# A change to a kernel

A Trainium2 kernel in raw Bass. Each change is traced through the code before it is run; then its result is given, and at the end why.

## The inputs

From the reference program:

~~~python
D_MODEL = 1024
BATCH = 1
SEQ = 1024
DEPTH = 1
D_MIX = D_MODEL
C_CONV = D_MIX // 2
V_HEAD = 64
N_HEADS = (D_MIX - C_CONV) // V_HEAD
QK_NOPE = 64
QK_ROPE = 32
QK_HEAD = QK_NOPE + QK_ROPE
Q_LORA = D_MODEL // 4
KV_LORA = D_MODEL // 8
CONV_K = 31
CONV_PAD = CONV_K // 2
D_FF = 256 * ((8 * D_MODEL // 3 + 255) // 256)
N_MOD = 9
W_IN_COLS = 2 * C_CONV + Q_LORA + KV_LORA + QK_ROPE
ROPE_THETA = 10000.0
Q_BLOCK = 128
EPS = 1e-6
kernel_name = "hybrid_conv_mla_macaron_adaln_encoder"
_drawn_inputs = setup_inputs
def setup_inputs(seed: int = 0) -> dict:
    key = jax.random.key(seed)
    ks = jax.random.split(key, 24)
    def w(k, shape, fan_in):
        return jax.random.normal(k, shape, jnp.float32) * (fan_in ** -0.5)
    def gain(k, shape):
        return 1.0 + 0.01 * jax.random.normal(k, shape, jnp.float32)
    def bias(k, shape):
        return 0.01 * jax.random.normal(k, shape, jnp.float32)
    L = DEPTH
    return {
        "x": jax.random.normal(ks[0], (BATCH, SEQ, D_MODEL), jnp.float32),
        "c": jax.random.normal(ks[1], (BATCH, D_MODEL), jnp.float32),
        "positions": jnp.broadcast_to(jnp.arange(SEQ, dtype=jnp.int32), (BATCH, SEQ)),
        "w_ada": w(ks[2], (L, D_MODEL, N_MOD * D_MODEL), D_MODEL),
        "b_ada": bias(ks[3], (L, N_MOD * D_MODEL)),
        "ffn1_wg": w(ks[4], (L, D_MODEL, D_FF), D_MODEL),
        "ffn1_wu": w(ks[5], (L, D_MODEL, D_FF), D_MODEL),
        "ffn1_wd": w(ks[6], (L, D_FF, D_MODEL), D_FF),
        "w_in": w(ks[7], (L, D_MODEL, W_IN_COLS), D_MODEL),
        "g_q_lat": gain(ks[8], (L, Q_LORA)),
        "g_kv_lat": gain(ks[9], (L, KV_LORA)),
        "w_q_up": w(ks[10], (L, Q_LORA, N_HEADS * QK_HEAD), Q_LORA),
        "w_kv_up": w(ks[11], (L, KV_LORA, N_HEADS * (QK_NOPE + V_HEAD)), KV_LORA),
        "g_q_head": gain(ks[12], (L, QK_HEAD)),
        "g_k_head": gain(ks[13], (L, QK_HEAD)),
        "conv_w": w(ks[14], (L, CONV_K, 1, C_CONV), CONV_K),
        "conv_b": bias(ks[15], (L, C_CONV)),
        "g_conv_ln": gain(ks[16], (L, C_CONV)),
        "b_conv_ln": bias(ks[17], (L, C_CONV)),
        "w_out": w(ks[18], (L, D_MIX, D_MODEL), D_MIX),
        "ffn2_wg": w(ks[19], (L, D_MODEL, D_FF), D_MODEL),
        "ffn2_wu": w(ks[20], (L, D_MODEL, D_FF), D_MODEL),
        "ffn2_wd": w(ks[21], (L, D_FF, D_MODEL), D_FF),
        "g_final": gain(ks[22], (L, D_MODEL)),
    }
def setup_inputs(seed=0):
    import zlib
    import numpy as np
    out = dict(_drawn_inputs(seed))
    spreads = {}
    factors = {'b_ada': 4.855,
     'g_q_lat': 8.0,
     'g_kv_lat': 8.0,
     'g_q_head': 8.0,
     'g_k_head': 8.0,
     'conv_b': 8.0,
     'g_conv_ln': 8.0,
     'b_conv_ln': 8.0,
     'g_final': 5.628}
    for name, (base, spread) in spreads.items():
        noise = np.random.default_rng([zlib.crc32(name.encode()), seed]).standard_normal(out[name].shape)
        drawn = base * np.exp(spread * noise) if base else spread * noise
        out[name] = __import__('jax').numpy.asarray(drawn.astype(out[name].dtype))
    for name, factor in factors.items():
        out[name] = (out[name] * factor).astype(out[name].dtype)
    return out
~~~

## The kernel

This version passes the check below. Parts that the changes do not touch are left out, as marked.

~~~python
from contextlib import ExitStack
import numpy as np
import concourse.bass as bass
from concourse import mybir
from concourse.alu_op_type import AluOpType as ALU
ACT = mybir.ActivationFunctionType
AX_X = mybir.AxisListType.X
F32 = mybir.dt.float32
F32R = mybir.dt.float32r
I32 = mybir.dt.int32
P = 128
HALF = 512
EPS = 1e-6
HI, LO = 0, 1
PASSES = ((HI, HI), (HI, LO), (LO, HI))
def build(nc, A, out):
    D = A["x"].shape[2]
    S = A["x"].shape[1]
    FF = A["ffn1_wg"].shape[2]
    KC = D // P
    NT = S // P
    NH = S // HALF
    THALF = NT // NH
# ... lines 24 to 26 left out
    CH = A["conv_b"].shape[1]
    CONV_K = A["conv_w"].shape[1]
    QL, KVL = A["g_q_lat"].shape[1], A["g_kv_lat"].shape[1]
    QK = A["g_q_head"].shape[1]
    NHD = A["w_q_up"].shape[2] // QK
    VH = (D - CH) // NHD
    NOPE = A["w_kv_up"].shape[2] // NHD - VH
# ... lines 34 to 39 left out
    ada_d = A["w_ada"][0].rearrange("(k p) n -> p k n", p=P)
# ... lines 41 to 50 left out
    with ExitStack() as ctx:
        def sem(name):
            return ctx.enter_context(nc.semaphore(name))
        def region(size, *variants):
            made = []
            for v in variants:
                with ExitStack() as inner:
                    used = 0
                    for name, shape, dt in v:
                        used += int(np.prod(shape[1:])) * 4
                        made.append(inner.enter_context(nc.sbuf_tensor(name, shape, dt)))
                    assert used <= size, (v, used, size)
            ctx.enter_context(nc.sbuf_tensor(f"region_{made[0].name}", [P, size // 4], F32))
            return made
        def sb(name, shape, dt=F32):
            return ctx.enter_context(nc.sbuf_tensor(name, shape, dt))
        KB = 1024
        ident = sb("ident", [P, P])
        ones = sb("ones", [P, P])
        CC = CH // P
# ... lines 71 to 79 left out
        zstat = sb("zstat", [P, 6 * NT])
# ... lines 81 to 83 left out
        NZ = W_IN_L // 2
        ACW = S + CONV_K + 1
        HC = KC // 2
        FORM = [P, 2, HC, HALF]
        H, T1, T4, ac, wq, kr, cs, cw, grot, rqk, _ac2, prod = region(
            32 * KB, [("H", [P, NT, D], F32)],
            [("T1", FORM, F32R), ("T4", FORM, F32R)],
            [("ac", [P, CC, ACW], F32), ("wq", [P, 2, QL // P, NHD * QK], F32R), ("kr", [P, NT, ROPE], F32),
# ... lines 92 to 103 stand in the diff
        X = (xh, xl)
        W1, ring, PX, PW, E0, E1, sq, rt = region(
            32 * KB, [("W1", [P, CPG, 2, 2, KC, P], F32R)],
            [("ring", [P, 8, 2, HC, P], F32R)],
            [("PX", [P, 2, 2, 2, HALF], F32R), ("PW", [P, 2, 2, 2, HALF], F32R)],
            [("E0", [P, NT, HALF], F32), ("E1", [P, NT, HALF], F32)],
# ... lines 110 to 125 stand in the diff
            [("rawt", [P, 12, HALF], F32)],
            [("_g4", [P, KC, GW], F32), ("late", [P, 4, HALF], F32)],
            [("_v16", [P, 4 * KB], F32), ("vec", [NV, P], F32)],
            [("wqr", [P, QL // P, 1024], F32), ("_u2", [P, KC, GW], F32), ("latb", [P, KC, NZ], F32)],
            [("_g3", [P, KC, GW], F32), ("_u3", [P, KC, GW], F32), ("wkv", [P, 2, NHD * 2 * NOPE], F32R)],
            [("slot", [P, 2, NT, QK], F32), ("qs", [P, NT, 2 * NHD], F32), ("_s2", [P, 384], F32), ("att", [P, CC, S], F32)],
            [("wor", [P, 2, D], F32)])
# ... lines 133 to 140 stand in the diff
             ("posc", [P, NT], F32)],
            [("zz", [P, NT, QL + KVL], F32)],
            [("pp", [P, 2, S], F32), ("gm_row", [P, D], F32)])
        tmp = sb("tmp", [P, 2, HALF])
        ps = ctx.enter_context(nc.psum_tensor("ps", [P, 8, HALF], F32))
# ... lines 146 to 153 left out
        ada01_in = [[sem(f"ada_block{st}_in{half}") for half in range(2)] for st in range(3)]
        first_step, first_sum, first_col = sem("first_step"), sem("first_sum"), sem("first_col")
# ... lines 156 to 166 left out
        sumsq, mean_sq, rms_inv, scaled = sem("sumsq"), sem("mean_sq"), sem("rms_inv"), sem("scaled")
# ... lines 168 to 207 left out
        def ffn_sems(n):
            base = {what: n * (many + IN_GLU.get(what, 0)) for what, many in IN_A_FFN.items()}
            g = counts(ffn_sem, base)
            def of(*names):
# ... lines 212 to 220 left out
            g.row_half, = of("row_half")
            g.hid = nc.dram_tensor(f"ffn{n}_hidden", (7, GROUPS, P, HALF), F32).ap()
            return g
# ... lines 224 to 229 stand in the diff
        gfin = XS[:, THALF + 2]
        fs = [ffn_sems(0), ffn_sems(1)]
# ... lines 232 to 242 left out
        up_scaled, up_hi, up_lo, up_mm, up_out = (sem(n) for n in ("up_scaled", "up_hi", "up_lo", "up_mm", "up_out"))
        qk_sq, kn_out, qk_sum_t, qk_sum, qk_mean, qk_rstd, rope = (sem(n) for n in (
# ... lines 245 to 248 left out
        slot_q, slot_k, k_ones = sem("slot_q"), sem("slot_k"), sem("k_ones")
        qk_turned, qk_hi, qk_lo = sem("qk_turned"), sem("qk_hi"), sem("qk_lo")
# ... lines 251 to 254 left out
        wo_in, wo_scaled, wo_hi, wo_lo = [sem("wo_in0"), sem("wo_in1")], sem("wo_scaled"), sem("wo_hi"), sem("wo_lo")
# ... lines 256 to 262 left out
        def act_hi_gu(e, f, g, c, gate_free, ms=(0, 1)):
# ... lines 264 to 281 left out
        def pe_gateup(e, f, n, g, first=False, after={}, ahead=KC, x_at=x_old, bank_free=None):
# ... lines 283 to 312 left out
        def dve_hidden(e, f, s):
            e.wait_ge(*f.silu(s + 1))
            c, h = FIRST_STEPS[s]
            to = tmp[:, s % 2] if s < 2 else HID[:, 2 * c + h]
# ... lines 317 to 699 left out
        def pe_down(e, f, after_step, after_tile):
# ... lines 701 to 706 left out
            for t in range(THALF):
# ... lines 708 to 710 left out
                    mm = pe_step(e, f, n, t)
# ... lines 712 to 718 stand in the diff
                .then_inc(sumsq, 1)
        def act_scale_row(e, n, t):
            e.wait_ge(rms_inv, n.tiles + t + 1)
            e.activation(n.rows(t), H[:, t], ACT.Copy, scale=stat[:, 2 * NT + t:2 * NT + t + 1]).then_inc(scaled, 1)
        def act_norm(e, n, shift, scale, ready, before_unit, before_rows, before_second=None):
# ... lines 724 to 799 left out
        def act_modulate(e, n, shift, scale, u):
# ... lines 801 to 804 left out
            e.activation(modulated_at(n, u), ps[:, n.banks[h][i % len(n.banks[h])]], ACT.Identity,
                         bias=modc[:, shift * KC + kc:shift * KC + kc + 1],
                         scale=modc[:, scale * KC + kc:scale * KC + kc + 1]).then_inc(modulated, 1)
# ... lines 808 to 822 left out
        def dve_ada_piece(e, v, kc, src=None):
# ... lines 824 to 826 left out
            if kc == 0:
# ... lines 828 to 833 left out
                e.tensor_scalar(ada_acc[:], src, silu_c[:, kc:kc + 1], None, ALU.mult).then_inc(ada_step, 1)
# ... lines 835 to 841 left out
        def acc_of(st):
            return ada_raw[:, st % 2, 0:2 * P * len(BLOCK_KC[st])]
# ... lines 844 to 851 stand in the diff
                    e.wait_ge(first_sum, st - 1)
                ins = e.tensor_scalar(acc, x, silu_c[:, 0:1], None, ALU.mult)
            else:
                e.wait_ge(first_step, n)
# ... lines 856 to 858 left out
            else:
                ins.then_inc(first_step, 1)
        def pe_block_sum(e, st):
            if st < BLOCKS - 1:
                e.wait_ge(first_step, (st + 1) * KC)
            else:
                e.wait_ge(ada_step, 2 * KC)
            for v in range(2):
                for j, kc in enumerate(BLOCK_KC[st]):
                    at = (v * len(BLOCK_KC[st]) + j) * P
# ... lines 869 to 874 left out
        def dve_block_column(e, st):
            if st < BLOCKS - 1:
                e.wait_ge(first_sum, st + 1)
            else:
                e.wait_ge(acc_used, 2)
            kcs = slice(BLOCK_KC[st][0], BLOCK_KC[st][-1] + 1)
            of_block = [x[:, 0:2 * KC].rearrange("p (v k) -> p v k", k=KC)[:, :, kcs] for x in (modc, ps[:, MISC], vect)]
            ins = e.tensor_tensor(*of_block, ALU.add)
            if st < BLOCKS - 1:
                ins.then_inc(first_col, 1)
            else:
                ins.then_inc(mod_ok, 2)
# ... lines 887 to 894 left out
        def dve_ada_half(e, v, h):
            e.wait_ge(acc_used, v * 2 + (h - 1))
            part = ada_acc[:, h * HALF:(h + 1) * HALF].rearrange("p (k j) -> p k j", j=P)
# ... lines 898 to 905 left out
        def dve_gate1_row(e, h):
            e.wait_ge(acc_used, 2 * G1 + h - 1)
            half = grow[:, h * HALF:(h + 1) * HALF]
# ... lines 909 to 1029 left out
        def dve_lo_x(e, n, u):
            h, i, kc = n.place(u)
            e.wait_ge(x_hi, n.units + u + 1)
            e.tensor_tensor(x_form(h, kc, LO), modulated_at(n, u), x_form(h, kc, HI).bitcast(F32), ALU.subtract).then_inc(x_lo, 1)
        def act_start(e, f, n):
            def square(t):
                e.wait_ge(x_in[t], 16)
                act_square(e, n, t)
            def weights(c, m):
                e.wait_ge(*(f.g_in, f.u_in)[m](16))
                e.activation(W1[:, c, m, HI], (rawg, rawu)[m][:, :, c * P:(c + 1) * P], ACT.Copy).then_inc(f.gu_hi.sem, 1)
# ... lines 1041 to 1047 left out
            def block(st):
                if st < BLOCKS - 1:
                    e.wait_ge(first_col, st + 1)
# ... lines 1051 to 1065 stand in the diff
            block(2)
            square(6)
            square(7)
# ... lines 1069 to 1082 left out
        def dve_start(e, f, n):
            def weights(m, c):
                e.wait_ge(*f.gu_hi(CPG * m + c + 1))
                e.tensor_tensor(W1[:, c, m, LO], (rawg, rawu)[m][:, :, c * P:(c + 1) * P], W1[:, c, m, HI].bitcast(F32),
                                ALU.subtract).then_inc(f.gu_lo.sem, 1)
            def steps(st, a, b):
                for c in range(a, b):
                    dve_block_step(e, st, c)
            def scale_row(t):
                e.wait_ge(rms_inv, n.tiles + t + 1)
# ... lines 1093 to 1111 stand in the diff
            for u in BLOCK_KC[1]:
                dve_lo_x(e, n, u)
            steps(2, 4, KC)
# ... lines 1115 to 1146 left out
        def pe_start(e, f, n):
# ... lines 1148 to 1172 left out
            for kc in range(2, KC):
# ... lines 1174 to 1177 left out
                for c in range(CPG):
                    for m in range(2):
# ... lines 1180 to 1186 stand in the diff
            for c in range(CPG):
                for i in range(KC):
# ... lines 1189 to 1305 left out
        TURNS = NHD // 2
        AUG = QK + 1
        def at(i, m):
            return (i + m // NU, m % NU)
# ... lines 1310 to 1329 left out
        def pe_max_row(e, i, m, first=False):
            i, m = at(i, m)
            e.wait_ge(s_max, i * 16 + (m * 4 + 4))
# ... lines 1333 to 1339 stand in the diff
                mm = e.matmul(ps[0:1, MISC, p * P:(p + 1) * P], negmax[:, m % 2, p:p + 1], ident[:], start=True, stop=True)
            mm.then_inc(m_row, 1)
# ... lines 1342 to 1344 left out
        def act_max_hi(e, i, m):
            i, m = at(i, m)
            e.wait_ge(m_row, i * 4 + (m + 1))
            e.activation(max_place(m, HI), ps[0:1, MISC], ACT.Copy).then_inc(m_hi, 1)
        def dve_max_lo(e, i, m):
            i, m = at(i, m)
            e.wait_ge(m_hi, i * 4 + (m + 1))
            e.tensor_tensor(max_place(m, LO), ps[0:1, MISC], max_place(m, HI).bitcast(F32), ALU.subtract).then_inc(m_lo, 1)
# ... lines 1353 to 1387 left out
        def dve_pv_recip(e, i, m, third):
            if third == 0:
                e.wait_ge(pv_copied, i * 4 + m)
            a, b = ((0, 192), (192, 352), (352, HALF))[third]
            e.reciprocal(grow[0:VH, HALF + a:HALF + b], grow[VH:2 * VH, a:b]).then_inc(pv_rec, 1)
        def dve_pv_scale(e, i, m):
            hp, h = (m - 1) % NU // NH, (m - 1) % NH
            chunk = i if m >= 1 else i - 1
            e.wait_ge(pv_rec, i * 12 + 3 * m)
            dst = att[hp * VH:(hp + 1) * VH, bass.ds(chunk, 1), h * HALF:(h + 1) * HALF].rearrange("p a q -> p (a q)")
            e.tensor_tensor(dst, grow[0:VH, 0:HALF], grow[0:VH, HALF:D], ALU.mult).then_inc(pv_out, 1)
        def act_v(e, i, hp, first=False):
# ... lines 1400 to 1408 left out
        def pe_turn_head(e, i, hp, n, first=False):
# ... lines 1410 to 1422 left out
        def act_head_unit(e, i, hp, n, first=False):
# ... lines 1424 to 1428 left out
        def dve_head_unit(e, i, hp, n, first=False):
            u, bank = head_unit(n, first)
            hp_, m, tok = head_place(hp, u)
            e.wait_ge(qk_hi, i * 8 + (hp * 4 + n + 1))
# ... lines 1433 to 1439 stand in the diff
            e.wait_ge(qk_sum, t + 1)
            e.tensor_scalar(qs[:, t], qs[:, t], 1.0 / QK, EPS, ALU.mult, ALU.add).then_inc(qk_mean, 1)
            e.wait_ge(qk_mean, t + 1)
            r, ms, power = (of_heads(x, slice(t, t + 1), *heads)
                            for x in (rqk, qs, mhalf[:].unsqueeze(1).broadcast_to([P, NT, 2 * NHD])))
# ... lines 1445 to 1451 stand in the diff
        def inv_rms(hd, m, tiles):
            return rqk[:, tiles].rearrange("p t (m h) -> p t m h", m=2)[:, :, m, bass.ds(hd, 1)]
        def pool_slot_k(e, hd, tiles, r):
            n = tiles.stop - tiles.start
            e.tensor_tensor(slot[:, 1, tiles, 0:NOPE], kn[:, tiles, bass.ds(hd, 1), :].rearrange("p t a d -> p t (a d)"),
                            r.broadcast_to([P, n, NOPE]), ALU.mult)
            return e.tensor_tensor(slot[:, 1, tiles, NOPE:QK], kr[:, tiles], r.broadcast_to([P, n, ROPE]), ALU.mult)
        def pool_slot_q(e, hd, tiles, r):
            n = tiles.stop - tiles.start
            return e.tensor_tensor(slot[:, 0, tiles], qn[:, tiles, bass.ds(hd, 1), :].rearrange("p t a d -> p t (a d)"),
                                   r.broadcast_to([P, n, QK]), ALU.mult)
        def pool_first_slots(e):
# ... lines 1464 to 1473 stand in the diff
            tiles = slice(0, NT)
            e.wait_ge(qk_turned, 3 if isinstance(hd, int) and hd == 1 else hd * 4 - 2)
            pool_slot_k(e, hd, tiles, inv_rms(hd, 1, tiles)).then_inc(slot_k, 1)
            e.wait_ge(qk_turned, hd * 4)
            pool_slot_q(e, hd, tiles, inv_rms(hd, 0, tiles)).then_inc(slot_q, 1)
        CT = TURNS - 1
        TT = (CONV_K - 1) // CT
# ... lines 1481 to 1484 left out
        def act_prod(e, i, n, first):
# ... lines 1486 to 1488 left out
            e.activation(prod[:, n % 2], ac[:, c, bass.ds(i * TT + k, S)], ACT.Copy,
                         scale=cw[:, c, bass.ds(i * TT + k, 1)]).then_inc(prod_ok, 1)
# ... lines 1491 to 1541 left out
        def dve_ln_var(e):
            e.wait_ge(ln_mm, 3)
            e.tensor_scalar(stat[:, 0:NT], ps[:, MISC, 0:NT], 1.0 / CH, 1e-5, ALU.mult, ALU.add).then_inc(ln_dve, 1)
        def dve_ln_diag(e):
            e.wait_ge(ln_pool, 7)
            e.tensor_tensor(pp[:, 1].rearrange("p (k j) -> p k j", k=NT), ident[:].unsqueeze(1).broadcast_to([P, NT, P]),
                            stat[:, NT:2 * NT].unsqueeze(2).broadcast_to([P, NT, P]), ALU.mult).then_inc(ln_dve, 1)
        def pe_ln_rstd(e):
            e.wait_ge(ln_dve, 2)
            e.wait_ge(s_max, 4 * NU * TURNS)
            for h in range(2):
                mm = e.matmul(ps[:, h], ones[:], pp[:, 1, h * HALF:(h + 1) * HALF], start=True, stop=True)
            mm.then_inc(ln_mm, 1)
# ... lines 1555 to 1558 left out
        def act_ln_swish(e):
            for c in range(CC):
# ... lines 1561 to 1567 stand in the diff
        def act_wo_hi(e, c):
            e.wait_ge(wo_scaled, c + 1)
            if c == 0:
                e.wait_ge(slot_k, NHD + 1)
            if c == 5:
                e.wait_ge(v_ok, NHD)
            if c == 7:
                e.wait_ge(pv_mm, 2 * NHD)
            e.activation(wo[:, c, HI], wor[:, c % 2], ACT.Copy).then_inc(wo_hi, 1)
        def dve_wo_lo(e, c):
            e.wait_ge(wo_hi, c + 1)
            e.tensor_tensor(wo[:, c, LO], wor[:, c % 2], wo[:, c, HI].bitcast(F32), ALU.subtract).then_inc(wo_lo, 1)
# ... lines 1580 to 1589 left out
        def mix_src(part, t):
            return (cv, att)[part][:, :, t * P:(t + 1) * P]
        MB = 3
# ... lines 1593 to 1606 stand in the diff
            e.wait_ge(consts, 1)
            for a, to, n in ((A["c"], V_C, KC), (A["b_ada"], V_BADA, N_MOD * KC)):
# ... lines 1609 to 1621 stand in the diff
                if n == 6 * GROUPS + 4:
                    e.wait_ge(*fs[0].cut_lo(2 * 6 * GROUPS))
# ... lines 1624 to 1632 left out
            e.dma_start(lata[:], win_d[:, :, 2 * CH:2 * CH + NZ]).then_inc(lat_in[0], 16)
            e.dma_start(cwr[0:CONV_K, :], A["conv_w"][0].rearrange("k a c -> k (a c)")).then_inc(small_in, 16)
            e.dma_start(posr[:], A["positions"].rearrange("a (t q) -> (a t) q", q=P)).then_inc(small_in, 16)
# ... lines 1636 to 1651 left out
            for n in range(2):
                half = slice(n * THALF, (n + 1) * THALF)
# ... lines 1654 to 1676 left out
        def _(e):
# ... lines 1678 to 1683 left out
            e.memset(ones[:], 1.0).then_inc(consts, 1)
# ... lines 1685 to 1689 left out
            e.wait_ge(scaled, ns[1].tiles + NT)
# ... lines 1691 to 1697 left out
            e.tensor_scalar(zstat[:, 2 * NT:3 * NT], zstat[:, 0:NT], 1.0 / QL, EPS, ALU.mult, ALU.add)
            e.tensor_scalar(zstat[:, 3 * NT:4 * NT], zstat[:, NT:2 * NT], 1.0 / KVL, EPS, ALU.mult, ALU.add)\
                .then_inc(z_rstd, 1)
# ... lines 1701 to 1708 stand in the diff
                    pool_slots(e, i + 1, m // NH)
                if not last:
# ... lines 1711 to 1715 left out
            pool_pair_sums(e, ((pp[:, 0], cv[:, 0], cv[:, 1]), (pp[:, 1], cv[:, 2], cv[:, 3]), (pp[:, 0], pp[:, 0], pp[:, 1])), 0)
            for c in range(3):
                pool_wo_scale(e, c)
# ... lines 1719 to 1729 stand in the diff
            pool_rstd(e, FINAL)
        @block.scalar
        def _(e):
# ... lines 1733 to 1735 left out
            for a, to, n in rows:
                e.dma_start(vec[to:to + n, :], a.rearrange("a (r q) -> (a r) q", q=P)).then_inc(small_in, 16)
            for m, g in enumerate(("g_q_head", "g_k_head")):
                e.dma_start(gains[0:NOPE, m:m + 1], A[g][:, 0:NOPE].rearrange("a d -> d a")).then_inc(small_in, 16)
# ... lines 1740 to 1820 left out
            for v in range(6):
                e.wait_ge(z_turned, v + 1)
                c, h = divmod(v, 2)
                e.activation(CZ[HI][:, c, h * HALF:(h + 1) * HALF], ps[:, 4 + v % 3], ACT.Copy).then_inc(z_hi, 1)
            sigmoid(5)
            e.wait_ge(up_scaled, QL // P)
            e.activation(wq[:, HI], wqr[:, :, 0:NHD * QK], ACT.Copy).then_inc(up_hi, 1)
            e.wait_ge(up_scaled, QL // P + 1)
            e.activation(wkv[:, HI], wkr, ACT.Copy).then_inc(up_hi, 1)
# ... lines 1830 to 1832 left out
            e.wait_ge(*U.mul(8))
# ... lines 1834 to 1859 stand in the diff
                for p in range(THALF):
                    if p == 0 and not (first and m < 2):
                        act_pv_copy(e, *at(i, m - 1))
                    if m % NH == 0 and not (last and m // NH == 1):
# ... lines 1864 to 1883 stand in the diff
            def weights_between(u):
# ... lines 1885 to 1913 left out
        def _(e):
# ... lines 1915 to 1957 left out
            for b in range(2):
                glu(b)
                e.wait_ge(wl_hi, b + 1)
                part = slice(b * NZ, (b + 1) * NZ)
# ... lines 1962 to 1968 left out
            RH = ROPE // 2
# ... lines 1970 to 1972 left out
            for h in range(2):
                part = slice(h * RH, (h + 1) * RH)
# ... lines 1975 to 2032 left out
            part = [rt[:, 2, n].rearrange("p h d -> p (h d)")[:, 0:NT * RH].rearrange("p (t d) -> p t d", t=NT) for n in range(4)]
# ... lines 2034 to 2038 left out
            def rotate_q(t, stage):
                rot = qn[:, t, :, NOPE:QK]
                pair = rot.rearrange("p h (s d) -> p h s d", s=2)
                by = [c[:, t:t + 1].unsqueeze(2).broadcast_to([P, NHD, 2, RH]) for c in (cos, sin)]
                to = [rt[:, 2 * n:2 * n + 2, t].rearrange("p s h d -> p h s d") for n in range(2)]
                if stage == 0:
                    e.tensor_tensor(rot, rot, grot[:, 0:1].broadcast_to([P, NHD, ROPE]), ALU.mult).then_inc(rot_step, 1)
                elif stage == 1:
                    e.wait_ge(rot_step, 3 * t + 1)
                    for n in range(2):
                        e.tensor_tensor(to[n], pair, by[n], ALU.mult).then_inc(rot_step, 1)
                else:
                    e.wait_ge(rot_step, 3 * t + 3)
                    e.tensor_tensor(pair[:, :, 0], to[0][:, :, 0], to[1][:, :, 1], ALU.subtract)
                    e.tensor_tensor(pair[:, :, 1], to[0][:, :, 1], to[1][:, :, 0], ALU.add).then_inc(rope, 1)
            for t in range(NT):
                e.wait_ge(qk_sq, 2 * t + 1)
                sl = sq[:, t % 2]
# ... lines 2057 to 2063 stand in the diff
                if t < NT - 1:
                    rotate_q(t, 2)
# ... lines 2066 to 2083 stand in the diff
                    if not (last and m == NU - 1):
                        dve_max(e, i, m + 1, p)
                    if m % NH == 0:
                        if not (last and m // NH == 1):
# ... lines 2088 to 2107 stand in the diff
                if t == 0 and part == 0:
                    e.wait_ge(ln_act, 2 * CC)
                    e.wait_ge(s_mm, 4 * NU * TURNS)
                if t == 0 and part == 1:
                    e.wait_ge(pv_out, NU * TURNS)
# ... lines 2113 to 2115 left out
                e.tensor_copy(dst, mix_src(part, t)).then_inc(mix_hi, 1)
                e.wait_ge(mix_hi, 2 * t + part + 1)
# ... lines 2118 to 2129 stand in the diff
            cut_mix(0, 1)
            dve_wo_lo(e, KC - 1)
# ... lines 2132 to 2167 left out
        def _(e):
# ... lines 2169 to 2243 left out
            e.wait_ge(up_out, 2 * NT - 2)
            pe_turn_head(e, 0, 0, 0, True)
            pe_turn_head(e, 0, 0, 1, True)
            e.wait_ge(up_out, 2 * NT)
# ... lines 2248 to 2252 left out
            e.wait_ge(k_ones, 3)
            def unit(i, m, first, last):
                for p in range(THALF):
                    if m % NH == 0 and not (last and m // NH == 1):
# ... lines 2257 to 2273 stand in the diff
                t, h = divmod(m, 2)
                if part == 0:
                    if m >= MB:
                        e.wait_ge(mix_added, m - MB + 1)
                    elif m == 2:
                        e.wait_ge(pv_copied, NU * TURNS)
# ... lines 2280 to 2287 stand in the diff
                if part == 1:
                    mm.then_inc(mix_mm, 1)
# ... lines 2290 to 2304 left out
def kernel(**inputs):
# ... lines 2306 to 2309 left out
    for name in _INS:
        a = np.ascontiguousarray(inputs[name])
        arrays[f"in_{name}"] = a
        A[name] = nc.dram_tensor(f"in_{name}", a.shape, mybir.dt.from_np(a.dtype), kind="ExternalInput").ap()
# ... lines 2314 to 2317 left out
~~~

## The check

Each version is built for the chip and then run in the instruction-level simulator with its race detector on. The run must end, and the outputs must be finite and agree with the reference within bounds. A version can fail by a data race, a semaphore race, a deadlock, NaN or inf, wrong values, a read of memory that it has not written, or a refusal by the build. The simulator fills memory that was never written with NaN and refuses most reads of bytes that still belong to an earlier tile.

## Change 1, to the kernel above

~~~diff
--- before.py
+++ after.py
@@ -92,12 +92,13 @@
              ("cs", [P, NT, ROPE], F32), ("cw", [P, CC, CONV_K + 2], F32), ("grot", [P, 2, ROPE], F32),
              ("rqk", [P, NT, 2 * NHD], F32)],
             [("_ac2", [P, CC, ACW], F32), ("prod", [P, 2, S], F32)])
-        xh, xl, B11, B21, B22, SG, HID, _x48, XS1, _x32, ada_wide, qn, kn, vn, vs, wo, xt = region(
+        xh, xl, B11, B21, B22, SG, HID, _x48, XS1, _x32, ada_wide, _x56, third_a, qn, kn, vn, vs, wo, xt = region(
             64 * KB, [("xh", [P, KC, S], F32R), ("xl", [P, KC, S], F32R)],
             [("B11", FORM, F32R), ("B21", FORM, F32R), ("B22", FORM, F32R), ("SG", [P, 4, HALF], F32),
              ("HID", [P, 4, HALF], F32)],
             [("_x48", [P, 12 * KB], F32), ("XS1", [P, THALF, D], F32)],
             [("_x32", [P, 8 * KB], F32), ("ada_wide", [P, KC, 2, 3 * P], F32)],
+            [("_x56", [P, 14 * KB], F32), ("third_a", [P, 2, 2, 3 * P], F32)],
             [("qn", [P, NT, NHD, QK], F32), ("kn", [P, NT, NHD, NOPE], F32), ("vn", [P, NT, NHD, VH], F32),
              ("vs", [P, 2, NT, 2 * VH], F32)],
             [("wo", [P, KC, 2, D], F32R)], [("xt", [P, 2 * KC * NH, HALF], F32)])
@@ -110,16 +111,21 @@
             [("sq", [P, 2, NHD * (QK + NOPE)], F32), ("rt", [P, 4, NT, NHD, ROPE // 2], F32),
             ])
         EX = (E0, E1)
-        PT, R3m, XS, _xs4, ada_first, T2, T3, wl, czh, czl, qkT, _x4, mixT = region(
+        PT, R3m, XS, _xs4, ada_first, _xs5, third_c, T2, T3, wl, czh, czl, qkT, _x4, mixT = region(
             32 * KB, [("PT", [P, 2, 2, 2, HALF], F32R), ("R3m", [P, NT, HALF], F32)], [("XS", [P, NT, D], F32)],
             [("_xs4", [P, THALF, D], F32), ("ada_first", [P, KC, 2, 2 * P], F32)],
+            [("_xs5", [P, THALF, D], F32), ("third_c", [P, HC, 2, 3 * P], F32)],
             [("T2", FORM, F32R), ("T3", FORM, F32R)],
             [("wl", [P, 2, KC, W_IN_L], F32R)],
             [("czh", [P, 3, S], F32R), ("czl", [P, 3, S], F32R)],
             [("qkT", [P, 2, 2, 2, S], F32R)],
             [("_x4", [P, NT // 2, D], F32), ("mixT", [P, 2, 2, KC, P], F32R)])
         CZ = (czh, czl)
-        ADA_AT = (ada_first, ada_wide, ada_wide)
+        def block_rows(st, c):
+            if st < 2:
+                return (ada_first, ada_wide)[st][:, c]
+            of, first = (third_a, 0) if c < 2 else (third_b, 2) if c < HC else (third_c, HC)
+            return of[:, c - first]
         BLOCK_KC = ((0, 1), (2, 3, 4), (5, 6, 7))
         rawg, rawu, sums, rawt, _g4, late, _v16, vec, wqr, _u2, latb, _g3, _u3, wkv, slot, qs, _s2, att, wor = region(
             24 * KB, [("rawg", [P, KC, GW], F32), ("rawu", [P, KC, GW], F32), ("sums", [P, 4, HALF], F32)],
@@ -133,8 +139,9 @@
         wkr = rawu[:].rearrange("p k n -> p (k n)")[:, 0:NHD * 2 * NOPE]
         cv, trig, base = region(16 * KB, [("cv", [P, CC, S], F32)],
                                     [("trig", [P, 4, NT, ROPE], F32)], [("base", [P, KC, HALF], F32)])
-        ada_raw, ada_acc, grow, B12, adat, lata, cwr, posr, posf, posc, zz, pp, gm_row = region(
+        ada_raw, ada_acc, grow, _r8, third_b, B12, adat, lata, cwr, posr, posf, posc, zz, pp, gm_row = region(
             16 * KB, [("ada_raw", [P, 2, D], F32), ("ada_acc", [P, D], F32), ("grow", [P, D], F32)],
+            [("_r8", [P, 2, D], F32), ("third_b", [P, 2, 2, 3 * P], F32)],
             [("B12", FORM, F32R)],
             [("adat", [P, 6, HALF], F32)],
             [("lata", [P, KC, NZ], F32), ("cwr", [P, CH], F32), ("posr", [NT, P], I32), ("posf", [NT, P], F32),
@@ -224,6 +231,7 @@
         t_add, t_hi, t_lo, g1_in = sem("t_add"), sem("t_hi"), sem("t_lo"), sem("g1_in")
         ns = [Norm(0, ((4, 5, 6), (6, 4, 5, 7)), True), Norm(1, ((4, 5, 6, 7), (4, 5, 6)), False),
               Norm(2, ((2, 3, 7), (4, 5, 6)), True)]
+        ns[0].aside = XS[:, NT - 1]
         ns[1].aside = base[:, 0:2].rearrange("p a b -> p (a b)")
         ns[2].aside = grow[:]
         FINAL = 3 * NT
@@ -712,7 +720,7 @@
                 mm.then_inc(f.step_mm.sem, 1)
                 after_tile(t)
         def act_square(e, n, t):
-            aside = t >= THALF and n.tiles > 0
+            aside = t >= THALF
             if aside and t > THALF:
                 e.wait_ge(sumsq, n.tiles + t)
             e.activation(n.aside if aside else n.rows(t), H[:, t], ACT.Square, accum_out=stat[:, t:t + 1])\
@@ -844,8 +852,8 @@
         def dve_block_step(e, st, c):
             n = st * KC + c
             if c % HC == 0:
-                e.wait_ge(ada01_in[st][c // HC], 32)
-            x = ADA_AT[st][:, c].rearrange("p v j -> p (v j)")
+                e.wait_ge(ada01_in[st][c // HC], 64 if (st, c) == (2, 0) else 32)
+            x = block_rows(st, c).rearrange("p v j -> p (v j)")
             acc = acc_of(st)
             if c == 0:
                 if st >= 2:
@@ -1051,15 +1059,19 @@
                 else:
                     e.wait_ge(mod_ok, 2)
                 units(BLOCK_KC[st])
-            for a, b in ((0, 1), (2, 3)):
-                square(a)
-                square(b)
-                weights(b // 2, 0)
-                act_scale_row(e, n, a)
-                act_scale_row(e, n, b)
+            square(0)
+            square(1)
+            act_scale_row(e, n, 0)
+            act_scale_row(e, n, 1)
+            square(2)
+            square(3)
+            weights(0, 0)
+            act_scale_row(e, n, 2)
+            act_scale_row(e, n, 3)
+            weights(1, 0)
+            block(0)
             for c in range(CPG):
                 weights(c, 1)
-            block(0)
             block(1)
             square(4)
             square(5)
@@ -1093,19 +1105,21 @@
                 if t == THALF:
                     e.wait_ge(scaled, THALF)
                 e.tensor_scalar(n.rows(t), H[:, t], stat[:, 2 * NT + t:2 * NT + t + 1], None, ALU.mult).then_inc(scaled, 1)
-            weights(0, 0)
+            steps(0, 0, HC)
             e.wait_ge(vec_tr, 2)
             e.tensor_copy(vect[:, V_CB:NV], ps[:, REST_BANK, V_CB:NV]).then_inc(vec_ok, 1)
             e.wait_ge(small_in, FIRST_SMALL)
             e.tensor_scalar(gains[0:QK, 0:1], gains[0:QK, 0:1], float(QK) ** -0.5, None, ALU.mult).then_inc(vec_ok, 1)
+            steps(0, HC, KC)
+            dve_block_column(e, 0)
+            weights(0, 0)
             weights(0, 1)
-            steps(0, 0, KC)
-            weights(1, 0)
-            dve_block_column(e, 0)
-            weights(1, 1)
+            steps(1, 0, HC)
             dve_lo_x(e, n, 0)
             dve_lo_x(e, n, 1)
-            steps(1, 0, KC)
+            weights(1, 0)
+            weights(1, 1)
+            steps(1, HC, KC)
             steps(2, 0, 1)
             dve_block_column(e, 1)
             steps(2, 1, 4)
@@ -1180,7 +1194,7 @@
                         mm = rows(c, m, 0, kc, False, kc == KC - 1)
                     if kc == KC - 1:
                         mm.then_inc(f.gu_mm.sem, 1)
-                if kc == 2:
+                if kc == 3:
                     for u in range(5, KC):
                         pe_turn_unit(e, n, u)
                     pe_block_sum(e, 2)
@@ -1333,7 +1347,7 @@
             if not first:
                 e.wait_ge(m_lo, i * 4 + m)
             ahead = m % NH == 1 and not (isinstance(i, int) and i == TURNS - 1 and m // NH == 1)
-            e.wait_ge(qk_lo, i * 8 + (4 * (m // NH) + (8 if ahead else 4)))
+            e.wait_ge(qk_lo, 3 if first else i * 8 + (4 * (m // NH) + (8 if ahead else 4)))
             if isinstance(i, int) and (i, m) == (TURNS - 1, 2):
                 e.wait_ge(ln_mean, 2 * CC)
             for p in range(THALF):
@@ -1433,7 +1447,8 @@
             e.scalar_tensor_tensor(out=qkT[0:QK, hp_, m, LO, tok], in0=ps[0:QK, bank], scalar=gains[0:QK, m:m + 1],
                                    in1=qkT[0:QK, hp_, m, HI, tok].bitcast(F32), op0=ALU.mult, op1=ALU.subtract)\
                 .then_inc(qk_lo, 1)
-        LATE = NT - 2
+        LATE = NT - 3
+        EARLY = 2
         def of_heads(x, tiles, a, b):
             return x[:, tiles].rearrange("p t (m h) -> p t m h", m=2)[:, :, :, a:b]
         def pool_inv_rms(e, t, heads=(0, NHD)):
@@ -1445,7 +1460,7 @@
             e.tensor_tensor(r, ms, power, ALU.pow).then_inc(qk_rstd, 1)
         def pool_late_inv_rms(e):
             for t in range(LATE, NT):
-                r, ms, power = (of_heads(x, slice(t, t + 1), 1, NHD)
+                r, ms, power = (of_heads(x, slice(t, t + 1), EARLY, NHD)
                                 for x in (rqk, qs, mhalf[:].unsqueeze(1).broadcast_to([P, NT, 2 * NHD])))
                 e.tensor_tensor(r, ms, power, ALU.pow).then_inc(qk_rstd, 1)
             e.wait_ge(qk_rstd, 2 * NT - LATE)
@@ -1464,10 +1479,12 @@
             for h in range(NH):
                 tiles = slice(h * THALF, (h + 1) * THALF)
                 for t in range(h * THALF, (h + 1) * THALF):
-                    pool_inv_rms(e, t, (0, 1) if t >= LATE else (0, NHD))
+                    pool_inv_rms(e, t, (0, EARLY) if t >= LATE else (0, NHD))
                 e.wait_ge(qk_rstd, (h + 1) * THALF)
+                e.wait_ge(rope, 1 + h * THALF)
+                e.wait_ge(kn_out, (h + 1) * THALF)
+                pool_slot_k(e, 0, tiles, inv_rms(0, 1, tiles)).then_inc(slot_k, 1)
                 e.wait_ge(rope, 1 + (h + 1) * THALF)
-                pool_slot_k(e, 0, tiles, inv_rms(0, 1, tiles)).then_inc(slot_k, 1)
                 pool_slot_q(e, 0, tiles, inv_rms(0, 0, tiles)).then_inc(slot_q, 1)
         def pool_slots(e, i, hp):
             hd = i * 2 + hp
@@ -1561,7 +1578,8 @@
                 e.wait_ge(ln_dve, 3 + c)
                 e.activation(cv[:, c], cv[:, c], ACT.Silu, bias=vect[:, V_LB + c:V_LB + c + 1],
                              scale=vect[:, V_LG + c:V_LG + c + 1]).then_inc(ln_act, 1)
-        WO_AT = {(1, 3): 0, (2, 0): 1, (2, 2): 2, (2, 3): 3, (3, 0): 4, (3, 1): 5, (3, 2): 6}
+        WO_HI_AT = {(1, 3): (0,), (2, 0): (1,), (2, 2): (2,), (3, 0): (3, 4), (3, 1): (5,)}
+        WO_LO_AT = {(1, 3): (0,), (2, 0): (1,), (2, 2): (2,), (3, 0): (3,), (3, 1): (4,), (3, 2): (5,)}
         def pool_wo_scale(e, c):
             e.wait_ge(wo_in[c % 2], 16 * (c // 2 + 1))
             e.tensor_tensor(wor[:, c % 2], wor[:, c % 2], gm_row[:], ALU.mult).then_inc(wo_scaled, 1)
@@ -1593,14 +1611,17 @@
         block = ctx.enter_context(nc.Block())
         @block.sync
         def _(e):
-            def load_block(st):
+            def load_block(st, half):
                 a, b = BLOCK_KC[st][0] * P, (BLOCK_KC[st][-1] + 1) * P
-                for half in range(2):
-                    c = slice(half * HC, (half + 1) * HC)
-                    if st == 2:
-                        e.wait_ge(first_step, KC + HC * (half + 1))
+                if st < 2:
+                    parts = ((slice(half * HC, (half + 1) * HC), (ada_first, ada_wide)[st][:, half * HC:(half + 1) * HC]),)
+                else:
+                    parts = ((slice(0, 2), third_a), (slice(2, HC), third_b)) if half == 0 else ((slice(HC, KC), third_c),)
+                if (st, half) == (2, 1):
+                    e.wait_ge(first_step, KC)
+                for c, to in parts:
                     for v in range(2):
-                        e.dma_start(ADA_AT[st][:, c, v], ada_d[:, c, v * D + a:v * D + b]).then_inc(ada01_in[st][half], 16)
+                        e.dma_start(to[:, :, v], ada_d[:, c, v * D + a:v * D + b]).then_inc(ada01_in[st][half], 16)
             def load_x(tiles):
                 for t in tiles:
                     e.dma_start(H[:, t], x_d[:, t]).then_inc(x_in[t], 16)
@@ -1609,13 +1630,16 @@
                 e.dma_start(vec[to:to + n, :], a.rearrange("a (r q) -> (a r) q", q=P)).then_inc(vec_in, 16)
             def load_weights(m):
                 e.dma_start((rawg, rawu)[m][:], ffn_w[0][m][:, :, 0:GW]).then_inc((fs[0].g_in, fs[0].u_in)[m].sem, 16)
+            load_block(0, 0)
             load_x((0, 1))
+            load_block(0, 1)
+            load_x((2, 3))
             load_weights(0)
-            load_x((2, 3))
+            load_block(1, 0)
             load_weights(1)
-            load_block(0)
-            load_block(1)
-            load_block(2)
+            load_block(1, 1)
+            load_block(2, 0)
+            load_block(2, 1)
             load_x(range(THALF, NT))
             sp_ffn(e, fs[0], ffn_w[0], x_d)
             def glu_weights(n):
@@ -1701,8 +1725,8 @@
             e.wait_ge(z_rstd, 1)
             e.tensor_tensor(zstat[:, 4 * NT:6 * NT], zstat[:, 2 * NT:4 * NT], mhalf[:], ALU.pow).then_inc(z_rstd, 1)
             pool_first_slots(e)
+            pool_slots(e, 0, 1)
             pool_late_inv_rms(e)
-            pool_slots(e, 0, 1)
             e.wait_ge(tap0, 2)
             def unit(i, m, first, last):
                 if m % NH == 1 and not last:
@@ -1719,11 +1743,11 @@
             e.wait_ge(ln_act, CC)
             pool_pair_sums(e, ((squares[0], squares[0], squares[1]), (squares[2], squares[2], squares[3]),
                                (pp[:, 0], squares[0], squares[2])), 3)
-            for c in range(3, 6):
+            for c in range(3, 5):
                 pool_wo_scale(e, c)
             e.wait_ge(ln_dve, 1)
             e.tensor_tensor(stat[:, NT:2 * NT], stat[:, 0:NT], mhalf[:, 0:NT], ALU.pow).then_inc(ln_pool, 1)
-            for c in range(6, KC):
+            for c in range(5, KC):
                 pool_wo_scale(e, c)
             pool_rstd(e, ns[2].tiles)
             pool_ffn(e, fs[1], ns[2])
@@ -1834,26 +1858,34 @@
             for t in range(NT):
                 e.wait_ge(up_mm, t + 1)
                 b = 4 * (t % 2)
+                if t == NT - 1:
+                    e.wait_ge(qk_sum_t, t - 1)
+                    sl = sq[:, t % 2]
+                    kv = ps[:, b + 2:b + 4].rearrange("p b (h d) -> p (b h) d", d=NOPE + VH)
+                    e.activation(sl[:, 0:NHD * QK].rearrange("p (b n) -> p b n", b=2), ps[:, b:b + 2, 0:NHD // 2 * QK], ACT.Square,
+                                 scale=zstat[:, 4 * NT + t:4 * NT + t + 1]).then_inc(qk_sq, 1)
+                    e.activation(sl[:, NHD * QK:NHD * (QK + NOPE)].rearrange("p (h d) -> p h d", d=NOPE), kv[:, :, 0:NOPE], ACT.Square,
+                                 scale=zstat[:, 5 * NT + t:5 * NT + t + 1]).then_inc(qk_sq, 1)
                 e.activation(qn[:, t].rearrange("p (b h) d -> p b (h d)", b=2), ps[:, b:b + 2, 0:NHD // 2 * QK], ACT.Copy,
                              scale=zstat[:, 4 * NT + t:4 * NT + t + 1]).then_inc(up_out, 1)
                 kv = ps[:, b + 2:b + 4].rearrange("p b (h d) -> p (b h) d", d=NOPE + VH)
                 e.activation(kn[:, t], kv[:, :, 0:NOPE], ACT.Copy, scale=zstat[:, 5 * NT + t:5 * NT + t + 1]).then_inc(kn_out, 1)
+                e.activation(vn[:, t], kv[:, :, NOPE:NOPE + VH], ACT.Copy, scale=zstat[:, 5 * NT + t:5 * NT + t + 1])\
+                    .then_inc(up_out, 1)
                 if t < NT - 1:
-                    e.activation(vn[:, t], kv[:, :, NOPE:NOPE + VH], ACT.Copy, scale=zstat[:, 5 * NT + t:5 * NT + t + 1])\
-                        .then_inc(up_out, 1)
-                e.wait_ge(up_out, 2 * t + 1)
-                e.wait_ge(kn_out, t + 1)
-                if t >= 2:
-                    e.wait_ge(qk_sum_t, t - 1)
-                sl = sq[:, t % 2]
-                e.activation(sl[:, 0:NHD * QK], qn[:, t].rearrange("p h d -> p (h d)"), ACT.Square).then_inc(qk_sq, 1)
-                e.activation(sl[:, NHD * QK:NHD * (QK + NOPE)], kn[:, t].rearrange("p h d -> p (h d)"), ACT.Square)\
-                    .then_inc(qk_sq, 1)
-                if t == NT - 1:
-                    e.activation(vn[:, t], kv[:, :, NOPE:NOPE + VH], ACT.Copy, scale=zstat[:, 5 * NT + t:5 * NT + t + 1])\
-                        .then_inc(up_out, 1)
+                    e.wait_ge(up_out, 2 * t + 1)
+                    e.wait_ge(kn_out, t + 1)
+                    if t >= 2:
+                        e.wait_ge(qk_sum_t, t - 1)
+                    sl = sq[:, t % 2]
+                    e.activation(sl[:, 0:NHD * QK], qn[:, t].rearrange("p h d -> p (h d)"), ACT.Square).then_inc(qk_sq, 1)
+                    e.activation(sl[:, NHD * QK:NHD * (QK + NOPE)], kn[:, t].rearrange("p h d -> p (h d)"), ACT.Square)\
+                        .then_inc(qk_sq, 1)
             for u in range(4):
                 act_head_unit(e, 0, 0, u, True)
+            for part, scale in ((HI, 1.0), (LO, 0.0)):
+                e.activation(qkT[QK:AUG, :, 1, part], ones[QK:AUG, 0:1].unsqueeze(2).broadcast_to([1, 2, S]), ACT.Copy, scale=scale)\
+                    .then_inc(k_ones, 1)
             act_max_hi(e, 0, 0)
             act_v(e, 0, 0, True)
             def unit(i, m, first, last):
@@ -1864,20 +1896,25 @@
                         act_head_unit(e, *next_head(i, m), p)
                     if p == 3 and not (last and m == NU - 1):
                         act_max_hi(e, i, m + 1)
+                    if last:
+                        for c in WO_HI_AT.get((m, p), ())[:1]:
+                            act_wo_hi(e, c)
                     if last and m == 2 and p < 2:
                         act_ln_square(e, 2 * p)
                         act_ln_square(e, 2 * p + 1)
                     if p == 3 and m % NH == 1 and not (last and m // NH == 1):
                         act_v(e, *next_head(i, m), first=first and m == 1)
                     act_exp(e, i, m, p)
-                    if last and (m, p) in WO_AT:
-                        act_wo_hi(e, WO_AT[m, p])
+                    if last:
+                        for c in WO_HI_AT.get((m, p), ())[1:]:
+                            act_wo_hi(e, c)
                     if not last:
                         for n in products(m, p, p + 1):
                             act_prod(e, i, n, first)
             run_units(e, unit)
             act_pv_copy(e, TURNS, -1)
             act_ln_swish(e)
+            act_wo_hi(e, KC - 2)
             act_pv_copy(e, TURNS, 0)
             act_wo_hi(e, KC - 1)
             f, n = fs[1], ns[2]
@@ -2057,7 +2094,8 @@
                 if t < NT - 1:
                     rotate_q(t, 0)
                 e.tensor_reduce(qs[:, t, 0:NHD], sl[:, 0:NHD * QK].rearrange("p (h d) -> p h d", d=QK), AX_X, ALU.add)
-                rotate_q(t, 1 if t < NT - 1 else 0)
+                if t < NT - 1:
+                    rotate_q(t, 1)
                 e.wait_ge(qk_sq, 2 * t + 2)
                 e.tensor_reduce(qs[:, t, NHD:2 * NHD], sl[:, NHD * QK:NHD * (QK + NOPE)].rearrange("p (h d) -> p h d", d=NOPE),
                                 AX_X, ALU.add).then_inc(qk_sum_t, 1)
@@ -2066,18 +2104,14 @@
                 e.wait_ge(qk_sum_t, t + 1)
                 e.tensor_tensor(qs[:, t, NHD:2 * NHD], qs[:, t, NHD:2 * NHD], krs[:, t:t + 1].broadcast_to([P, NHD]),
                                 ALU.add).then_inc(qk_sum, 1)
-            rotate_q(NT - 1, 1)
-            rotate_q(NT - 1, 2)
-            for u in range(2):
-                dve_head_unit(e, 0, 0, u, True)
-            e.tensor_copy(qkT[QK:AUG, :, 1, HI], ones[QK:AUG, 0:1].unsqueeze(2).broadcast_to([1, 2, S])).then_inc(k_ones, 1)
-            e.tensor_scalar(qkT[QK:AUG, :, 1, LO], ones[QK:AUG, 0:1].unsqueeze(2).broadcast_to([1, 2, S]), 0.0, None,
-                            ALU.mult).then_inc(k_ones, 1)
-            e.wait_ge(rope, 1 + NT)
-            for u in range(2, 4):
+            e.wait_ge(up_out, 2 * NT - 1)
+            for stage in range(3):
+                rotate_q(NT - 1, stage)
+            for u in range(3):
                 dve_head_unit(e, 0, 0, u, True)
             for p in range(THALF):
                 dve_max(e, 0, 0, p, True)
+            dve_head_unit(e, 0, 0, 3, True)
             dve_max_lo(e, 0, 0)
             def unit(i, m, first, last):
                 for p in range(THALF):
@@ -2088,20 +2122,26 @@
                             dve_head_unit(e, *next_head(i, m), p)
                     elif not last:
                         dve_tap(e, i * DTT + (DT + m // NH * 2 + p // 2), (p % 2,))
+                    if last and m == 2 and p == 3:
+                        dve_pv_recip(e, *at(i, m - 1), 2)
                     if p == 3 and not (last and m == NU - 1):
                         dve_max_lo(e, i, m + 1)
+                    if last and m >= 2:
+                        for c in WO_LO_AT.get((m, p), ()):
+                            dve_wo_lo(e, c)
+                    if last and m == 3 and p == 0:
+                        dve_ln_var(e)
                     if not (first and m < 2):
-                        if p < 3:
+                        if p == 3:
+                            dve_pv_scale(e, *at(i, m - 1))
+                        elif not (last and m == 2 and p == 2):
                             dve_pv_recip(e, *at(i, m - 1), p)
-                        else:
-                            dve_pv_scale(e, *at(i, m - 1))
                     if last and m == 1 and p in (1, 2):
                         dve_ln_mean(e, p - 1)
+                    if last and m == 1:
+                        for c in WO_LO_AT.get((m, p), ()):
+                            dve_wo_lo(e, c)
                     if last and m == 3 and p == 1:
-                        dve_ln_var(e)
-                    if last and (m, p) in WO_AT:
-                        dve_wo_lo(e, WO_AT[m, p])
-                    if last and m == 3 and p == 2:
                         dve_ln_diag(e)
             run_units(e, unit)
             def cut_mix(t, part):
@@ -2118,12 +2158,12 @@
                 dst = mixT[:, t % 2, LO, part * CC:(part + 1) * CC]
                 e.tensor_tensor(dst, mix_src(part, t), mixT[:, t % 2, HI, part * CC:(part + 1) * CC].bitcast(F32),
                                 ALU.subtract).then_inc(mix_lo, 1)
-            dve_pv_recip(e, TURNS, -1, 0)
-            dve_pv_recip(e, TURNS, -1, 1)
             dve_ln_scale(e)
-            dve_pv_recip(e, TURNS, -1, 2)
+            for third in range(3):
+                dve_pv_recip(e, TURNS, -1, third)
             dve_pv_scale(e, TURNS, -1)
             cut_mix(0, 0)
+            dve_wo_lo(e, KC - 2)
             for third in range(3):
                 dve_pv_recip(e, TURNS, 0, third)
             dve_pv_scale(e, TURNS, 0)
@@ -2257,17 +2297,18 @@
                         pe_turn_head(e, *next_head(i, m), p)
                     if not (last and m == NU - 1):
                         pe_max(e, i, m + 1, p)
+                    if last and m == 3 and p == 3:
+                        pe_ln_rstd(e)
                     pe_scores(e, i, m, p)
                     if p == THALF - 1 and not (last and m == NU - 1):
                         pe_max_row(e, i, m + 1)
                     if last and m == 1 and p in (1, 2):
                         pe_ln_mean(e, p - 1)
-                    if last and m == 3 and p == 1:
+                    if last and m == 3 and p == 0:
                         pe_ln_var(e)
                     if not (first and m == 0):
                         pe_pv(e, i, m, p)
             run_units(e, unit)
-            pe_ln_rstd(e)
             for p in range(THALF):
                 pe_pv(e, TURNS, 0, p)
             def pe_mix(m, part):
@@ -2280,8 +2321,8 @@
                 if h == 0:
                     e.wait_ge(mix_lo, 2 * t + 1 + part)
                 for c in range(part * CC, (part + 1) * CC):
-                    if m == 0 and c in (0, KC - 1):
-                        e.wait_ge(wo_lo, KC - 1 if c == 0 else KC)
+                    if m == 0 and c in (0, CC, KC - 1):
+                        e.wait_ge(wo_lo, {0: CC, CC: KC - 1, KC - 1: KC}[c])
                     for k, (wx, xx) in enumerate(PASSES):
                         mm = e.matmul(ps[:, 4 + m % MB], mixT[:, t % 2, xx, c], wo[:, c, wx, h * HALF:(h + 1) * HALF],
                                       start=(c == 0 and k == 0), stop=(c == KC - 1 and k == 2))
~~~

### Trace

Step 1. Hunks in order.
- Regions: `third_a`, `third_b`, `third_c` join three unions; `ADA_AT` becomes `block_rows`.
- `ns[0].aside = XS[:, NT - 1]`; `act_square` uses it for t>=4.
- `dve_block_step` waits 64 at (2,0).
- The ACT and DVE start sequences are reordered; PE turns units 5..7 at kc 3.
- First `pe_max_row` waits `qk_lo` 3.
- `LATE` is 5, `EARLY` 2; first slots get split waits; head 1 slots precede the late powers.
- Tables `WO_HI_AT` and `WO_LO_AT`; Pool scales 3,4 then 5..7.
- SP loads by half block.
- ACT's last up tile squares from PSUM; `k_ones` moves to ACT.
- DVE: last rotation, head unit 3, and layer-norm steps move.
- `pe_ln_rstd`, `pe_ln_var` and the `wo_lo` waits of `pe_mix` move.

Step 2. Bytes. `third_a` is 2*2*384*4 = 6 KiB after 56, ending at 62 of 64. `third_b` is 6 KiB after 8, ending at 14 of 16. `third_c` is 4*2*384*4 = 12 KiB after 16, ending at 28 of 32. All fit. Row `XS[:,7]` is 28..32 KiB, so it misses `third_c` but covers `ada_first` c 6,7.

Step 3. Can square(4) overwrite `ada_first` while it is read? ACT runs it after `block(1)`, whose `e.wait_ge(first_col, st + 1)` needs DVE's column 1, queued behind all block 0 steps. Closed. Squares 5..7 wait `sumsq` 5..7, which serialises the shared row. DVE's row 7 scale needs `rms_inv` 8, hence square 7.

Step 4. Does the load of `third_c` hit `ada_first`? Half 1 waits `first_step` >= 8, all eight block 0 steps. `scale_row` for tiles 4..7 comes after `steps(2, 4, KC)` and `dve_block_column(e, 2)`, whose `acc_used` wait, behind PE's `ada_step` wait, covers those reads. `third_a` and `third_b` load with no wait, but lie outside `ada_wide` (32..56 KiB) and `ada_raw` (0..8). `third_b` covers `ada_acc` and half of `grow`; the printed writers of `ada_acc` are DVE pieces. Who writes `grow` early, perhaps under `g1_in`, is left out.

Step 5. Load counts. (2,0): two parts by two v by 16 = 64, the wait. (2,1): 32, waited at c=4. Blocks 0,1: 32 per half. c=2,3 read `third_b` under the 64. Sound.

Step 6. Start cycle? ACT `gu_hi` order is (c0,m0),(c1,m0),(c0,m1),(c1,m1), matching `CPG * m + c + 1` = 1,2,3,4. DVE: block 0 steps, column 0, weights 1,2, half of block 1, lo_x 0,1 (needs ACT `block(0)`), then weights 3,4, which ACT issues straight after `block(0)`. Column 1 follows, then ACT `block(1)`. After its `consts` wait, SP waits in these start loads only on block 0 steps. PE at kc 3 needs `x_lo` 4; DVE issues lo_x 2..4 before `steps(2, 4, KC)`, and `pe_block_sum(e, 2)` waits only for those steps. No cycle in printed lines; PE lines 1148 to 1172 are left out.

Step 7. DVE now reads `silu_c` first in `steps(0, 0, HC)`, with no `gu_hi` wait ahead. The printed body has no wait on its producer; lines 1915 to 1957 before the call are left out. This stays a risk, not a finding.

Step 8. Last up tile. ACT waits `qk_sum_t` 6, so sq[1] of tile 5 is reduced. Output [P,2,384] matches `ps[:, b:b+2, 0:384]`; kv gives [P,8,64], matching the other view. Square with scale s gives (s x)^2, the old value. PSUM reads by ACT are legal. `up_out` becomes 15 on qn and 16 on vn; vn is the last bank read, and PE waits 16. DVE waits 15 before rotating qn tile 7; `rot_step` is 21 before it, and the stage waits 22 and 24 hold.

Step 9. Pool. Slot K half 0 waits `rope` 1, the roped key, and `kn_out` 4; half 1 waits 5 and 8. Q waits 5 and 9. For tiles 5..7 heads 0,1 get powers before head 1 slots read them; `qk_rstd` 8 was waited. The late part adds 3, and waits 16-5 = 11. Slot reuse waits `qk_turned` 3 and 4. Fine.

Step 10. `k_ones` on ACT: partition 96 start, shapes [1,2,S] both sides. It follows four `act_head_unit` calls and `up_mm` 8, so the old `czh` bytes there are finished. `ones` came from Pool's memset; ACT has since waited on Pool's `rms_inv`. Only `e.wait_ge(k_ones, 3)` is printed.

Step 11. `qk_lo` 3: units follow the slots k0,q0,k1,q1, so unit 3 is q half 1. Scores of m=0 need three. `pe_max(e, 0, 1, p)` needs q half 1: its HI part is covered by `k_ones` 3, behind `qk_hi` 4 on ACT's FIFO, if the third increment is the only other one. DVE reads unit 3's bank after the maxima while PE may write MISC; whether that bank is MISC is in left-out `head_unit`. Whether `pe_max` reads LO or waits itself is also left out. `dve_max_lo` comes after unit 3, so `m_lo` covers the later scores. This is the tightest place.

Step 12. Output weights. HI order 0,1,2,3,4,5, then 6 after swish, 7 last; LO the same. Chunk 3: Pool needs the squares of m=2 and `wo_lo` 2. Chunk 4 needs chunk 2's LO at (2,2). Chunk 5 needs `ln_dve` 1 and chunk 3's LO, both DVE at (3,0); ACT waits for it at (3,1). `ln_dve` 1 needs PE's `pe_ln_var` at (3,0), after scores(3,0), and ACT's chunk 3 wait needs none of that. Chunks 6,7 need LO 4 and 5, issued at (3,1),(3,2). No cycle. Overlay: chunks 0..4 cover qn and kn, 5,6 vn under `v_ok`, 7 vs under `pv_mm`.

Step 13. `pe_ln_rstd` at (3,3) waits `ln_dve` 2, from DVE at (3,1), which needs `ln_pool` 7 from Pool's power after `ln_dve` 1. It writes banks 0,1 after `s_max` 64. Could scores(3,3) use banks 0,1? In the passing code nothing printed orders the last exp before that write, which points to other banks; the score banks themselves are left out. `pe_ln_var` writes MISC after scores(3,0), whose max row must already be cut.

Step 14. `dve_pv_recip` third 2 at (2,3) runs once: p=2 is skipped by its `elif`, p=3 goes to scale after three `pv_rec`. `pe_mix` waits 4 for c 0..3, 7 for 4..6, 8 for 7: each chunk is covered.

Step 15. No printed line yields a fault. The riskiest access is the first max row with `qk_lo` 3 beside DVE's unit 3. Next are `silu_c` and `third_b` over `grow`. If one fails, a data race would be met first. The forecast is a pass.

Verdict before the run: it passes the check (chance of passing: 73 in 100).

### Result

The version passed the check. It also gave the right result on a Trainium2 chip.

## Why change 1 passed

A near version failed with a data race:

~~~text
RaceCondition: Single-core race (core 0)
READ(third_c) without proper synchronization with prior op WRITE(XS) which is Activation instruction #31, but this READ is only synchronized with Activation instructions through #30.
Prior Instruction I-2736 : ACT Activation wait:S[x_in4]>=16 out=[dt.float32@XS_set+4096:[[8192, 128], [1, 1024]], dt.float32@stat_set+4:[[32, 128], [1, 1]]] in=[dt.float32@H_set+4096:[[8192, 128], [1, 1024]], 0, 1, 0] func=ActivationFunctionType.Square  update:S[sumsq]++1
[cut]
~~~

From that version to this one:

~~~diff
--- before.py
+++ after.py
@@ -232,4 +232,5 @@
         ns = [Norm(0, ((4, 5, 6), (6, 4, 5, 7)), True), Norm(1, ((4, 5, 6, 7), (4, 5, 6)), False),
               Norm(2, ((2, 3, 7), (4, 5, 6)), True)]
+        ns[0].aside = XS[:, NT - 1]
         ns[1].aside = base[:, 0:2].rearrange("p a b -> p (a b)")
         ns[2].aside = grow[:]
@@ -720,5 +721,5 @@
                 after_tile(t)
         def act_square(e, n, t):
-            aside = t >= THALF and n.tiles > 0
+            aside = t >= THALF
             if aside and t > THALF:
                 e.wait_ge(sumsq, n.tiles + t)
~~~

The easiest place to break is block 2's second half. `third_c` sits after `_xs5`, at 16 to 28 KiB of its region, exactly over rows 4 to 6 of `XS`. ACT issues `square(4)` after `block(1)`, while DVE may still be in `steps(2, 1, 4)` or `steps(2, 4, KC)`. No printed wait orders that square against those reads.

The near version lacked `ns[0].aside = XS[:, NT - 1]` and kept `n.tiles > 0`, so the first norm's squares wrote `n.rows(t)`. Its message shows an ACT Square waiting on `x_in4`, writing `XS_set+4096` (element 4096 is row 4, at 16 KiB), and a read of `third_c` not synchronised with it. The reader is likely DVE's step at c 4 or 5.

Here squares 4 to 7 all write row 7, at 28 to 32 KiB, clear of `third_c`. Row 7 does cover `ada_first` c 6 and 7, but `e.wait_ge(first_col, st + 1)` in `block(1)` stands behind every block 0 step on DVE. The shared row is kept in order by `e.wait_ge(sumsq, n.tiles + t)`.

The load of `third_c` over `ada_first` is held by `e.wait_ge(first_step, KC)`. The deciding rule, that overlapping accesses on two engines, one of them a write, need a wait between them, comes from the message and the Trainium skill's overview; the overlap comes from the code.

The trace in hindsight. The forecast was right. Steps 2 and 3 decided it: step 2 places row 7 outside `third_c`, and step 3 closes the overlap with `ada_first` and the sharing of the row. The trace ranked the first max row as riskiest, while the near version broke at the square's destination.

Step 4 rested on left-out lines for where `scale_row` is called. Steps 6, 7, 10, 11, 12 and 13 also leaned on left-out lines: PE's start, the producer of `silu_c`, the third `k_ones` increment, the unit order and banks, Pool's squares, the score banks. The pass settles these for the simulator; the chip's right result is a separate run and shows only that this version worked there.

To carry over. When a prefetch buffer is laid over rows that an engine also uses as throwaway output for an accumulation, compute the byte range of each throwaway write and find the wait that orders it against every reader of the overlay.
